# Layer-1 first gate moved onto the transposed-weight row-sum path: AdaV class, DRAM round trip for the gate row, host tables adaT_w and rows_d

A Trainium2 kernel in Tile, reviewed for correctness before it was run.

## The reference

~~~python
import jax, jax.numpy as jnp
from jax import lax
import numpy as np
D_MODEL = 1024
BATCH = 1
SEQ = 256
DEPTH = 2
GRID_W = 64
CTX_LEN = 256
N_MIXERS = 2
D_FF = 4 * D_MODEL
CONV_WIDTH = 31
CONV_DIM = D_MODEL
MLSTM_INNER = 2 * D_MODEL
MLSTM_HEADS = 4
MLSTM_HEAD_DIM = MLSTM_INNER // MLSTM_HEADS
QKV_CONV_WIDTH = 5
CHUNK = 128
N_A = (DEPTH + 1) // 2
N_B = DEPTH // 2
ALPHA = (2 * DEPTH) ** 0.25
BETA = (8 * DEPTH) ** -0.25
LN_EPS = 1e-5
kernel_name = 'hybrid_conformer_mlstm_dit_block'
def layer_norm(x, g, b):
    xf = x.astype(jnp.float32)
    mu = jnp.mean(xf, axis=-1, keepdims=True)
    var = jnp.mean(jnp.square(xf - mu), axis=-1, keepdims=True)
    return ((xf - mu) * lax.rsqrt(var + LN_EPS) * g.astype(jnp.float32) + b.astype(jnp.float32)).astype(x.dtype)
def adaln(cvec, w, b):
    return jnp.split(jax.nn.silu(cvec) @ w + b, 6, axis=-1)
def modulate(x, shift, scale):
    return x * (1 + scale) + shift
def dwconv(x, w):
    return lax.conv_general_dilated(x, w[:, None, :], window_strides=(1,), padding='SAME',
                                    dimension_numbers=('NWC', 'WIO', 'NWC'),
                                    feature_group_count=x.shape[-1])
def sq_relu_mlp(u, w1, w2):
    return jnp.square(jax.nn.relu(u @ w1)) @ w2
def conformer_conv(u, rows, w_pw1, b_pw1, w_dw, b_dw, ln_g, ln_b, w_pw2, b_pw2):
    a = u @ w_pw1 + b_pw1
    a = a[..., :CONV_DIM] * jax.nn.sigmoid(a[..., CONV_DIM:])
    bsz, s, ch = a.shape
    if rows is None:
        a = dwconv(a, w_dw)
    else:
        a = dwconv(a.reshape(bsz * rows, GRID_W, ch), w_dw).reshape(bsz, s, ch)
    a = jax.nn.silu(layer_norm(a + b_dw, ln_g, ln_b))
    return a @ w_pw2 + b_pw2
def mlstm_chunk_scan(q, k, v, i_pre, f_pre, state):
    bsz, nh, s, dh = q.shape
    nc = s // CHUNK
    def to_chunks(t):
        return jnp.moveaxis(t.reshape(bsz, nh, nc, CHUNK, *t.shape[3:]), 2, 0)
    lf = jax.nn.log_sigmoid(f_pre)
    lower = jnp.tril(jnp.ones((CHUNK, CHUNK), dtype=bool))
    def step(carry, xs):
        C, n, m = carry
        qc, kc, vc, ic, lfc = xs
        bcum = jnp.cumsum(lfc, axis=-1)
        dlog = bcum[..., :, None] - bcum[..., None, :] + ic[..., None, :]
        dlog = jnp.where(lower, dlog, -jnp.inf)
        inter = bcum + m[..., None]
        m_row = jnp.maximum(inter, jnp.max(dlog, axis=-1))
        scores = jnp.einsum('bhtd,bhsd->bhts', qc, kc) * jnp.exp(dlog - m_row[..., None])
        w_inter = jnp.exp(inter - m_row)
        num = jnp.einsum('bhts,bhsd->bhtd', scores, vc) + w_inter[..., None] * jnp.einsum('bhtd,bhde->bhte', qc, C)
        den = jnp.sum(scores, axis=-1) + w_inter * jnp.einsum('bhtd,bhd->bht', qc, n)
        h = num / jnp.maximum(jnp.abs(den), jnp.exp(-m_row))[..., None]
        b_last = bcum[..., -1]
        dk = b_last[..., None] - bcum + ic
        m_new = jnp.maximum(b_last + m, jnp.max(dk, axis=-1))
        wk = jnp.exp(dk - m_new[..., None])[..., None] * kc
        decay = jnp.exp(b_last + m - m_new)
        C_new = decay[..., None, None] * C + jnp.einsum('bhsd,bhse->bhde', wk, vc)
        n_new = decay[..., None] * n + jnp.sum(wk, axis=2)
        return (C_new, n_new, m_new), h
    state, h = lax.scan(step, state, (to_chunks(q), to_chunks(k), to_chunks(v), to_chunks(i_pre), to_chunks(lf)))
    h = jnp.moveaxis(h, 0, 2).reshape(bsz, nh, s, dh)
    return h, state
def mlstm_features(u, w_up, w_conv, b_conv, w_q, w_k, w_v, w_gate, b_gate, w_o, b_o):
    up = u @ w_up
    xm, z = up[..., :MLSTM_INNER], up[..., MLSTM_INNER:]
    xc = jax.nn.silu(dwconv(xm, w_conv) + b_conv)
    q, k, v = xc @ w_q, xc @ w_k, xm @ w_v
    gates = jnp.concatenate([q, k, v], axis=-1) @ w_gate + b_gate
    o = jax.nn.sigmoid(xm @ w_o + b_o)
    return xc, z, q, k, v, gates, o
def to_heads(t):
    bsz, s, _ = t.shape
    return jnp.transpose(t.reshape(bsz, s, MLSTM_HEADS, MLSTM_HEAD_DIM), (0, 2, 1, 3)).astype(jnp.float32)
def bidir_scan(feats, states):
    _, _, q, k, v, gates, _ = feats
    qh = to_heads(q)
    kh = to_heads(k) * (MLSTM_HEAD_DIM ** -0.5)
    vh = to_heads(v)
    g = jnp.moveaxis(gates.astype(jnp.float32), -1, 1)
    i_f, f_f, i_b, f_b = jnp.split(g, 4, axis=1)
    h_f, st_f = mlstm_chunk_scan(qh, kh, vh, i_f, f_f, states[0])
    flip = lambda t: jnp.flip(t, axis=2)
    h_b, st_b = mlstm_chunk_scan(flip(qh), flip(kh), flip(vh), flip(i_b), flip(f_b), states[1])
    return h_f, flip(h_b), (st_f, st_b)
def mlstm_output(feats, h_f, h_b, gn_g, skip, w_down):
    xc, z, _, _, _, _, o = feats
    bsz, s, _ = o.shape
    from_heads = lambda t: jnp.transpose(t, (0, 2, 1, 3)).reshape(bsz, s, MLSTM_INNER)
    of = o.astype(jnp.float32)
    hsum = of[..., :MLSTM_INNER] * from_heads(h_f) + of[..., MLSTM_INNER:] * from_heads(h_b)
    hh = hsum.reshape(bsz, s, MLSTM_HEADS, MLSTM_HEAD_DIM)
    mu = jnp.mean(hh, axis=-1, keepdims=True)
    var = jnp.mean(jnp.square(hh - mu), axis=-1, keepdims=True)
    hn = ((hh - mu) * lax.rsqrt(var + LN_EPS)).reshape(bsz, s, MLSTM_INNER) * gn_g.astype(jnp.float32)
    y = (hn.astype(xc.dtype) + skip * xc) * jax.nn.silu(z)
    return y @ w_down
def mlstm_mixer(u, uc, need_ctx, w_up, w_conv, b_conv, w_q, w_k, w_v, w_gate, b_gate, w_o, b_o, gn_g, skip, w_down):
    p_in = (w_up, w_conv, b_conv, w_q, w_k, w_v, w_gate, b_gate, w_o, b_o)
    bsz = u.shape[0]
    zero_state = (jnp.zeros((bsz, MLSTM_HEADS, MLSTM_HEAD_DIM, MLSTM_HEAD_DIM), jnp.float32),
                  jnp.zeros((bsz, MLSTM_HEADS, MLSTM_HEAD_DIM), jnp.float32),
                  jnp.zeros((bsz, MLSTM_HEADS), jnp.float32))
    fc = mlstm_features(uc, *p_in)
    hf_c, hb_c, ctx_states = bidir_scan(fc, (zero_state, zero_state))
    fl = mlstm_features(u, *p_in)
    hf, hb, _ = bidir_scan(fl, ctx_states)
    y = mlstm_output(fl, hf, hb, gn_g, skip, w_down).astype(u.dtype)
    yc = mlstm_output(fc, hf_c, hb_c, gn_g, skip, w_down).astype(u.dtype) if need_ctx else None
    return y, yc
def setup_inputs(seed: int = 0) -> dict:
    key = jax.random.key(seed)
    ks = iter(jax.random.split(key, 48))
    def nrm(shape, scale):
        return jax.random.normal(next(ks), shape, jnp.float32) * scale
    D, E, H = D_MODEL, MLSTM_INNER, MLSTM_HEADS
    i_bias = nrm((N_B, 2, H), 0.1)
    f_bias = jnp.linspace(3.0, 6.0, H)[None, None, :] + nrm((N_B, 2, H), 0.1)
    b_gate = jnp.concatenate([i_bias[:, 0], f_bias[:, 0], i_bias[:, 1], f_bias[:, 1]], axis=-1)
    return {
        'x': nrm((BATCH, SEQ, D), 1.0),
        'c': nrm((BATCH, D), 1.0),
        'ctx': nrm((BATCH, CTX_LEN, D), 1.0),
        'c_ctx': nrm((D,), 1.0),
        'ada_w': nrm((DEPTH, D, 6 * D), 0.5 * D ** -0.5),
        'ada_b': nrm((DEPTH, 6 * D), 0.02),
        'ln1_g': 1.0 + nrm((DEPTH, D), 0.05),
        'ln1_b': nrm((DEPTH, D), 0.02),
        'ln2_g': 1.0 + nrm((DEPTH, D), 0.05),
        'ln2_b': nrm((DEPTH, D), 0.02),
        'mlp_w1': nrm((DEPTH, D, D_FF), D ** -0.5),
        'mlp_w2': nrm((DEPTH, D_FF, D), BETA * D_FF ** -0.5),
        'conv_w_pw1': nrm((N_A, D, 2 * CONV_DIM), D ** -0.5),
        'conv_b_pw1': nrm((N_A, 2 * CONV_DIM), 0.02),
        'conv_w_dw': nrm((N_A, CONV_WIDTH, CONV_DIM), CONV_WIDTH ** -0.5),
        'conv_b_dw': nrm((N_A, CONV_DIM), 0.02),
        'conv_ln_g': 1.0 + nrm((N_A, CONV_DIM), 0.05),
        'conv_ln_b': nrm((N_A, CONV_DIM), 0.02),
        'conv_w_pw2': nrm((N_A, CONV_DIM, D), BETA * CONV_DIM ** -0.5),
        'conv_b_pw2': nrm((N_A, D), 0.02),
        'ml_w_up': nrm((N_B, D, 2 * E), D ** -0.5),
        'ml_w_conv': nrm((N_B, QKV_CONV_WIDTH, E), QKV_CONV_WIDTH ** -0.5),
        'ml_b_conv': nrm((N_B, E), 0.02),
        'ml_w_q': nrm((N_B, E, E), E ** -0.5),
        'ml_w_k': nrm((N_B, E, E), E ** -0.5),
        'ml_w_v': nrm((N_B, E, E), E ** -0.5),
        'ml_w_gate': nrm((N_B, 3 * E, 4 * H), (3 * E) ** -0.5),
        'ml_b_gate': b_gate,
        'ml_w_o': nrm((N_B, E, 2 * E), E ** -0.5),
        'ml_b_o': nrm((N_B, 2 * E), 0.02),
        'ml_gn_g': 1.0 + nrm((N_B, E), 0.05),
        'ml_skip': 1.0 + nrm((N_B, E), 0.05),
        'ml_w_down': nrm((N_B, E, D), BETA * E ** -0.5),
    }
def reference(x, c, ctx, c_ctx, ada_w, ada_b, ln1_g, ln1_b, ln2_g, ln2_b, mlp_w1, mlp_w2,
              conv_w_pw1, conv_b_pw1, conv_w_dw, conv_b_dw, conv_ln_g, conv_ln_b, conv_w_pw2, conv_b_pw2,
              ml_w_up, ml_w_conv, ml_b_conv, ml_w_q, ml_w_k, ml_w_v, ml_w_gate, ml_b_gate, ml_w_o, ml_b_o,
              ml_gn_g, ml_skip, ml_w_down):
    rows = x.shape[1] // GRID_W
    h, hc = x, ctx
    for i in range(DEPTH):
        need_ctx = i < DEPTH - 1
        j = i // N_MIXERS
        sh1, sc1, g1, sh2, sc2, g2 = adaln(c[:, None, :], ada_w[i], ada_b[i])
        csh1, csc1, cg1, csh2, csc2, cg2 = adaln(c_ctx, ada_w[i], ada_b[i])
        u = modulate(h, sh1, sc1)
        uc = modulate(hc, csh1, csc1)
        if i % N_MIXERS == 0:
            cp = (conv_w_pw1[j], conv_b_pw1[j], conv_w_dw[j], conv_b_dw[j], conv_ln_g[j], conv_ln_b[j],
                  conv_w_pw2[j], conv_b_pw2[j])
            y = conformer_conv(u, rows, *cp)
            yc = conformer_conv(uc, None, *cp) if need_ctx else None
        else:
            y, yc = mlstm_mixer(u, uc, need_ctx, ml_w_up[j], ml_w_conv[j], ml_b_conv[j], ml_w_q[j], ml_w_k[j],
                                ml_w_v[j], ml_w_gate[j], ml_b_gate[j], ml_w_o[j], ml_b_o[j], ml_gn_g[j],
                                ml_skip[j], ml_w_down[j])
        h = layer_norm(ALPHA * h + g1 * y, ln1_g[i], ln1_b[i])
        h = layer_norm(ALPHA * h + g2 * sq_relu_mlp(modulate(h, sh2, sc2), mlp_w1[i], mlp_w2[i]), ln2_g[i], ln2_b[i])
        if need_ctx:
            hc = layer_norm(ALPHA * hc + cg1 * yc, ln1_g[i], ln1_b[i])
            hc = layer_norm(ALPHA * hc + cg2 * sq_relu_mlp(modulate(hc, csh2, csc2), mlp_w1[i], mlp_w2[i]),
                            ln2_g[i], ln2_b[i])
    return h
_drawn_inputs = setup_inputs
def setup_inputs(seed=0):
    import zlib
    import numpy as np
    out = dict(_drawn_inputs(seed))
    spreads = {}
    factors = {'ada_b': 3.146,
     'conv_b_pw1': 8.0,
     'conv_b_dw': 8.0,
     'conv_ln_g': 8.0,
     'conv_ln_b': 22.548,
     'conv_b_pw2': 8.0,
     'ml_b_conv': 8.0,
     'ml_b_o': 25.839,
     'ml_gn_g': 28.757,
     'ml_skip': 27.235}
    for name, (base, spread) in spreads.items():
        noise = np.random.default_rng([zlib.crc32(name.encode()), seed]).standard_normal(out[name].shape)
        drawn = base * np.exp(spread * noise) if base else spread * noise
        out[name] = __import__('jax').numpy.asarray(drawn.astype(out[name].dtype))
    for name, factor in factors.items():
        out[name] = (out[name] * factor).astype(out[name].dtype)
    return out
~~~

## The kernel before

This version passed the check below.

Parts that the change does not touch are left out, as marked.

~~~python
from contextlib import ExitStack, nullcontext
import concourse.bass as bass
import concourse.tile as tile
from concourse import mybir
from concourse.masks import make_identity, make_lower_triangular, make_upper_triangular
from concourse._compat import with_exitstack
F32 = mybir.dt.float32
F32R = mybir.dt.float32r
I32 = mybir.dt.int32
AF = mybir.ActivationFunctionType
ALU = mybir.AluOpType
P = 128
D = 1024
DT = D // P
E = 2048
ET = E // P
FF = 4096
T = 512
C = 256
H = 4
DH = E // H
NTAP = 31
L = 128
QTAP = 5
ALPHA = 4.0 ** 0.25
EPS = 1e-5
NEG = -1e30
NW = 4
# ... lines 29 to 41 left out
_VECS = [
# ... lines 43 to 49 left out
_OFF = {}
# ... lines 51 to 54 left out
NV = _n
SIN = [0.04908738521150206, -1.9713259752628328e-05, 2.375024666952367e-09, -1.362541721690793e-13,
       4.5547093986116045e-18, -9.525127885874304e-23]
MAGIC = 1.5 * 2.0 ** 23
@with_exitstack
def hybrid_kernel(ctx: ExitStack, tc: tile.TileContext, xT, vecs_d, taps_d, bdw_d, ada0_w, ada_w, adaT_w, adaU_w, wg_d, pw1a, pw1, pw2, w1_0, w2_0,
                  w1_1, w2_1, up_x, up_z, wv, wo, bo_d, wk, wq, wqT, wdown, rows_d, out):
    nc = tc.nc
    PSUM = bass.MemoryType.PSUM
    con = ctx.enter_context(tc.tile_pool(name="con", bufs=1))
    wp = ctx.enter_context(tc.tile_pool(name="wp", bufs=1))
    tp = ctx.enter_context(tc.tile_pool(name="tp", bufs=1))
    xp = ctx.enter_context(tc.tile_pool(name="xp", bufs=1))
    pp = ctx.enter_context(tc.tile_pool(name="pp", bufs=1, space=PSUM))
    dp = ctx.enter_context(tc.tile_pool(name="dp", bufs=1, space=bass.MemoryType.DRAM))
# ... lines 70 to 73 left out
    def tmp(tag, dt=F32):
        return tp.tile([P, T], dt, tag=tag, name=nm(tag), bufs={"E": 4, "S": 2, "L": 2, "F": 1}[tag])
    def maker(pool, tag, bufs):
        def make(dt=F32):
            return pool.tile([P, T], dt, tag=tag, name=nm(tag), bufs=bufs)
        return make
    X = maker(xp, "x", DT)
    def psum(tag="mm"):
        return pp.tile([P, 512], F32, tag=tag, name=nm(tag), bufs={"mm": 3, "ln": 2, "fl": 1, "cv": 2}[tag])
    phase = []
    def open_pool(name):
        cm = tc.tile_pool(name=name, bufs=1)
# ... lines 86 to 89 left out
    vecs = con.tile([P, NV], F32, name="vecs")
# ... lines 91 to 98 left out
    HL = L // 2
    exact = dict(channel_multiplier=0, allow_small_or_imprecise_dtypes=True)
    pc = con.tile([P, 8], F32, name="pc")
# ... lines 102 to 106 left out
    ident = con.tile([P, P], F32, name="ident")
    make_identity(nc, ident)
    ones_r = con.tile([P, P], F32R, name="ones")
    ones = ones_r.bitcast(F32)
    nc.vector.memset(ones, 1.0)
    inv_h = con.tile([P, P], F32, name="inv_h")
    nc.vector.memset(inv_h, 1.0 / DH)
    inv_c = con.tile([P, 1], F32, name="inv_c")
    nc.vector.memset(inv_c, 1.0 / D)
    eps = con.tile([P, 1], F32, name="eps")
    nc.vector.memset(eps, EPS)
    def raw_load(src):
        raw = wp.tile([P, 2048], F32, tag="raw", name=nm("raw"), bufs=3)
        loaded[0] = nc.sync.dma_start(raw[:, :src.shape[-1]], src).ins
        return raw
    loaded = [None]
    def split(hi, lo, src):
        c = nc.scalar.copy(hi, src)
        lastsub[0] = nc.vector.tensor_tensor(lo, src, hi.bitcast(F32), op=ALU.subtract).ins
# ... lines 126 to 128 left out
    def split_w(src, make=None):
# ... lines 130 to 137 left out
        hi = wp.tile([P, 1024], F32R, tag="wh", name=nm("wh"), bufs=NW)[:, :n]
        lo = wp.tile([P, 1024], F32R, tag="wl", name=nm("wl"), bufs=NW)[:, :n]
# ... lines 140 to 249 left out
    def gemm2_steps(w_ap, groups, rhs, order, epi, keep, ko=0, pre=None, again=None, two=None):
        ws = dict(pre or {})
        raws = {}
        def weights_of(m):
# ... lines 254 to 258 left out
            return ws[m]
        for i, (s, sl) in enumerate(order):
            r = [(h_[:, sl], l_[:, sl]) for h_, l_ in rhs] if not isinstance(rhs, dict) else rhs[s]
            k0 = ko if i == 0 else 0
            if k0:
                if two:
                    pss = [two[m // 2][:, HALVES[m % 2][1]] for m in range(k0)]
                else:
                    pss = [psum("mm" if m < 3 else "cv")[:, :C] for m in range(k0)]
                for m in range(k0):
                    weights_of(m)
# ... lines 270 to 275 left out
                yield
            for m in again if i and again else range(k0, 2 * len(groups)):
                w = weights_of(m)
                ps = psum()[:, :C]
# ... lines 280 to 283 left out
    cs = con.tile([P, DT, 48], F32, name="cs")
    nc.vector.memset(cs, 0.0)
    ada = [con.tile([P, 48, 2], F32, name=f"ada{l}") for l in range(2)]
    mark_unit = [None]
    def ada_mm(ps, blocks, v=0, first=True, last=True, kts=range(DT)):
        for kt in kts:
            j = kt % 4
            a = mark_unit[0] = nc.tensor.matmul(ps[32 * j:32 * j + 32], cs[:, kt, 14 - 2 * v:46 - 2 * v], blocks[kt],
                                 start=first and kt < 4, stop=last and kt >= 4, tile_position=(0, 32 * j))
            if pin[0]:
                tc.keep_in_program_order(a)
    def ada_fold(sb, n, nu=1, tag="fl"):
        tr = psum(tag)
        for b in range(n // P):
# ... lines 298 to 302 left out
    def ada_load(l, u, make=None, halves=(0, 1)):
        ts = []
        for half in halves:
            if make is None:
                raw = raw_load(ada_w[l, u, half])
                ts += [raw[:, i * 512:(i + 1) * 512] for i in range(4)]
            else:
                for i in range(4):
                    t = make()
                    nc.sync.dma_start(t, ada_w[l, u, half, :, i * 512:(i + 1) * 512])
                    ts.append(t)
        return ts
    class Ada:
        def __init__(self, l, u0, nu):
            self.l, self.u0, self.nu, self.n = l, u0, nu, 0
        def mm(self, blocks=None, kts=range(DT)):
            n = self.n
            if n == 0 and 0 in kts:
                self.ps = psum("fl")
            ada_mm(self.ps, blocks or ada_load(self.l, self.u0 + n), n, n == 0, n == self.nu - 1, kts)
            if DT - 1 not in kts:
# ... lines 324 to 330 left out
                    nc.vector.tensor_copy(self.sb, self.ps)
        def end(self):
            nu, o = self.nu, _OFF[f"ada_b{self.l}"][0] + 4 * self.u0
            tr = ada_fold(self.sb, 512, nu)
            nc.vector.tensor_tensor(
                ada[self.l][:, 4 * self.u0:4 * (self.u0 + nu), :].rearrange("p (v b) s -> p b v s", b=4),
                tr[:, 0:8 * nu].rearrange("p (b v s) -> p b v s", b=4, s=2),
                vecs[:, o:o + 4 * nu].rearrange("p (v b o) -> p b v o", b=4, o=1).broadcast_to([P, 4, nu, 2]), op=ALU.add)
    class AdaV:
        def __init__(self, l, units, streams, rows=()):
            self.l, self.units, self.streams, self.i, self.acc = l, list(units) + list(rows), streams, 0, []
            self.ncol, self.loads = len(units), []
        def step(self):
            n, kt = divmod(self.i - len(self.loads), DT)
            if n == len(self.units):
                return
            w = self.loads.pop(0) if self.loads else self.load()
            if self.i < DT * len(self.units):
                self.loads.append(self.load())
            if n < self.ncol:
                b, half = divmod(kt, 2)
                col = 4 * self.units[n] + b
                for s in self.streams:
                    row_sum(self.l, col, s, half, w, tmp("S") if s == 0 else w)
                return
            if kt == 0:
                self.acc.append(tmp("S"))
            a, c = self.acc[-1], cs[:, kt, 14 + self.streams[0]:15 + self.streams[0]]
            if kt == 0:
                nc.vector.tensor_scalar(a, w, c, None, op0=ALU.mult)
            else:
                nc.vector.scalar_tensor_tensor(a, w, c, a, op0=ALU.mult, op1=ALU.add)
        def load(self):
            n, kt = divmod(self.i, DT)
            u = self.units[n]
            w = adp.tile([P, 512], F32, tag="ar", name=nm("ar"), bufs=2)
            nc.sync.dma_start(w, adaT_w[u - 2 * (u > 5) if self.l else u - 2, kt // 2, kt % 2] if n < self.ncol
                              else ada_w[self.l, u, kt // 4, :, kt % 4 * 512:kt % 4 * 512 + 512])
            self.i += 1
            return w
        def row(self, i, dst):
            parts = tmp("E", F32R), tmp("E", F32R)
            split(*parts, self.acc[i])
            ps = psum(("mm", "fl")[i])
            for k, part_ in enumerate(parts):
                nc.tensor.matmul(ps, ones_r, part_, start=k == 0, stop=k == 1)
            with tc.high_priority(-300):
                nc.vector.tensor_tensor(dst, ps, dst, op=ALU.add)
    def ad(l, s, which):
        i = ["sh1", "sc1", "g1", "sh2", "sc2", "g2"].index(which)
        return ada[l][:, i * DT:(i + 1) * DT, s]
    def comb(l, gname, bname, sc, sh, streams=(0, 1)):
        ca = con.tile([P, 2, DT], F32, name=nm("ca"))
        cb = con.tile([P, 2, DT], F32, name=nm("cb"))
        for s in streams:
            nc.vector.scalar_tensor_tensor(ca[:, s, :], ad(l, s, sc), 1.0, VA(gname), op0=ALU.add, op1=ALU.mult)
            nc.vector.scalar_tensor_tensor(cb[:, s, :], ad(l, s, sc), 1.0, VA(bname), op0=ALU.add, op1=ALU.mult)
            nc.vector.tensor_tensor(cb[:, s, :], cb[:, s, :], ad(l, s, sh), op=ALU.add)
        return ca, cb
    def alpha_cols(gname, bname):
        t = con.tile([P, 2, DT], F32, name=nm("al"))
# ... lines 392 to 395 left out
    LO, HI = slice(0, C), slice(C, T)
    HALVES = [(0, LO), (1, HI)]
    class Norm:
        def __init__(self, n, bufs):
            self.n, self.ts, self.i = n, [], 0
            self.acc, self.k, self.s2 = bufs
        def add(self, t):
            if t is self.ts[0]:
                d_ = con.tile([P, 1], F32, name=nm("warm"))
                nc.scalar.activation(d_, eps, AF.Sqrt)
            elif t is self.ts[1]:
                nc.vector.tensor_tensor(self.acc, self.ts[0], t, op=ALU.add)
            else:
                nc.vector.tensor_tensor(self.acc, self.acc, t, op=ALU.add)
        def mean(self):
            kp = psum("ln")[:, :self.n]
            nc.tensor.matmul(kp, inv_h, self.acc, start=True, stop=True)
            nc.scalar.copy(self.k, kp)
        def feed(self, t):
            self.ts.append(t)
            if len(self.ts) <= 4:
                self.add(t)
                return
            if len(self.ts) == 5:
                self.mean()
            for x_ in self.ts[self.i:]:
                self.shift(x_)
        square = "L"
        def shift(self, t):
# ... lines 425 to 432 left out
            if self.i == 5:
                nc.vector.tensor_tensor(self.acc, self.ts[4], t, op=ALU.add)
            elif self.i > 5:
                nc.vector.tensor_tensor(self.acc, self.acc, t, op=ALU.add)
            self.i += 1
        def finish(self):
# ... lines 439 to 442 left out
            with tc.issue_after(a.ins):
                for b in range(nb):
                    nc.tensor.matmul(ps[:, b:b + 1], self.acc[:, b * P:(b + 1) * P], inv_c, start=True, stop=True)
            mv = con.tile([P, 2 * nb], F32, name=nm("lc"))
            nc.vector.tensor_copy(mv, ps[:, :2 * nb])
            mu, ms = mv[:, :nb], mv[:, nb:]
            m2 = con.tile([P, nb], F32, name=nm("lc"))
# ... lines 450 to 452 left out
            rn = con.tile([P, 2 * nb], F32, name=nm("lc"))
# ... lines 454 to 497 left out
    U = maker(qa, "u", 3 * DT)
    padp = open_pool("pads")
    F = maker(padp, "F", 5)
# ... lines 501 to 504 left out
    sc1 = con.tile([P, 2, DT], F32, name="sc1p")
    sh1 = con.tile([P, 2, DT], F32, name="sh1p")
    o0 = _OFF["ada_b0"][0]
    st = {}
    def start0(f):
        t = X()
        raw = wp.tile([P, 2048], F32, tag="raw", name=nm("raw"), bufs=3)
# ... lines 512 to 550 left out
    tab = padp.tile([P, 3 * L], F32, name="tab")
    F0, G1, G2 = [tab[:, i * L:(i + 1) * L] for i in range(3)]
    WCS = padp.tile([P, 2, L], F32, name="WCS")
    HCS = padp.tile([P, 4, 2, C], F32, name="HCS")
    def sines(t_, tz, sq_, keep=lambda o: o, mid=None, last=None):
        keep(nc.vector.tensor_scalar(tz, t_, 1.0 / L, MAGIC, op0=ALU.mult, op1=ALU.add))
        keep(nc.vector.tensor_scalar(tz, tz, MAGIC, -float(L), op0=ALU.subtract, op1=ALU.mult))
# ... lines 558 to 579 left out
    bdw = padp.tile([P, D], F32, name="bdw")
# ... lines 581 to 586 left out
    sgc = con.tile([P, 2 * DT], F32, name="sgc")
# ... lines 588 to 598 left out
    with tc.issue_after(wsin.ins):
        fold = con.tile([P, 16], F32, name="fold")
# ... lines 601 to 648 left out
    foldg = con.tile([P, 16], F32, name="foldg")
# ... lines 650 to 674 left out
    FH, FL = [padp.tile([P, L], F32R, name=n_) for n_ in ("FH", "FL")]
    split(FH, FL, F0)
    mc = padp.tile([P, 3], F32, name="mc")
# ... lines 678 to 680 left out
    def masked(name, i_):
        ts = [padp.tile([P, L], F32R, name=name + n_) for n_ in "hl"]
# ... lines 683 to 687 left out
    WIN = [[(F96, 0)], [(ge32, 0), (lt32, 1)], [(ge96, 0), (F96, 1)], [(ge32, 1)]]
# ... lines 689 to 698 left out
    wgp = [gate_w(0, qa.tile([P, T], F32, name="wgq0")),
           con.tile([P, T], F32, name="wgq").rearrange("p (k c) -> p k c", c=32)]
# ... lines 701 to 731 left out
    def rows_tile():
        return xp.tile([P, 2, D], F32, tag="res", name=nm("res"), bufs=1)
    A = padp.tile([P, 4, D], F32, name="A")
    a_dr = [dp.tile([P, 4, 2 * P], F32, name=f"a_dr{h}") for h in range(2)]
    Y = [[U() for _ in range(2)] for _ in range(4)]
    bst = con.tile([P, 4, 2, 6], F32, name="bst")
# ... lines 738 to 839 left out
    def token_norm(pair):
        mv = con.tile([P, 2, 4], F32, name=nm("mv"))
# ... lines 842 to 922 left out
    c_dr = dp.tile([2, D], F32, name="c_dr")
    def c_rows(dst):
        for k in range(4):
            mark["rows"] = nc.sync.dma_start(dst[k // 2][k % 2], c_dr[k // 2:k // 2 + 1, k % 2 * 512:k % 2 * 512 + 512].broadcast_to([P, 512])).ins
    def row_sum(l, col, s, half, w, dump):
        o = ada[l][:, col, s:s + 1]
        nc.vector.tensor_tensor_reduce(dump, w, crow[s][half], 1.0, o if half else V(f"ada_b{l}", col),
# ... lines 930 to 945 left out
    warm = con.tile([P, 1], F32, name="warm")
# ... lines 947 to 1011 left out
    HD = maker(hp, "hid", 2 * DT)
    lnp = norm_pair(maker(hp, "ln", 3))
    gb = con.tile([P, 2, DT], F32, name="gb")
# ... lines 1015 to 1042 left out
    side = silu(1)
    for i, _ in enumerate(gemm2_steps(pw2, range(4), sact, HALVES, pw2_epi, HD, ko=4, pre=pre2, two=lead2)):
        if i == 0:
            ada_s2.end()
        for _ in range(Z.nsilu):
            next(side, None)
    def mlp(w1, w2, uu, res, n, g2, feed, hmake, after, each1=None, each=None, keep=None, pre=None):
        def part(c):
            hid = {}
            def e1(m, ps, s=None, sl=slice(0, n)):
# ... lines 1053 to 1055 left out
                if m not in hid:
                    if n == T:
                        hid[m] = hmake(F32R), hmake(F32R)
                    else:
                        t = hmake(F32R)
                        hid[m] = t[:, :n], t[:, n:2 * n]
                split(hid[m][0][:, sl], hid[m][1][:, sl], q)
                if each1:
                    each1(c, m, s)
# ... lines 1065 to 1084 left out
            else:
                gemm(w2[c], range(4), hs, n, e2, ko=Z.kw2)
        for c in range(4):
            part(c)
    al = alpha_cols("ln1_g0", "ln1_b0")
    def after0(c):
        if c == 0:
            for f in range(DT):
                nc.vector.tensor_scalar(x[f], x[f], al[:, 0, f:f + 1], al[:, 1, f:f + 1], op0=ALU.mult, op1=ALU.add)
    ada_n1, ada_n2 = AdaV(1, range(4), (0, 1)), AdaV(1, range(6, 10), (1,), (4, 5))
    ada_g2 = AdaV(0, (10, 11), (0, 1))
    t = hp.tile([P, D], F32, name="crow")
    crow[:] = [[t[:, 0:512], t[:, 512:1024]], [tmp("L"), tmp("L")]]
    Norm.square = "S"
    with tc.issue_after(loaded[0]):
        c_rows(crow)
    def each1(c, m, s):
        if c == 0 and uside:
            for _ in range(Z.nu2):
                next(uside[0], None)
        if c == 0 and m > 2:
            for _ in range(1 if m < 6 else 3):
                ada_g2.step()
        if c in (1, 2):
            ada_n1.step()
    def each0(c, m, s):
        if c < 3:
            (ada_g2 if c == 0 and m < 4 else ada_n1).step()
    lns = norm_pair(maker(hp, "ln", 3))
    cab1, u1, sides = [], {}, []
    AGAIN = [4, 5, 6, 7, 0, 1, 2, 3]
    def feed0(m, s):
        sl = HALVES[s][1]
        lns[s].feed(x[m][:, sl])
        if len(lns[s].ts) == DT:
            lns[s].finish()
            if not cab1:
# ... lines 1122 to 1139 left out
    XM = maker(qc, "xm", 16)
    def B(name):
        return qc.tile([P, 2, C + 8], F32, tag="pad", name=nm(name), bufs=4)
    v_dr = [dp.tile([P, 4, DH], F32, name=f"v_dr{h}") for h in range(H)]
    zs_dr = [dp.tile([P, 8, C], F32, name=f"zs_dr{h}") for h in range(H)]
    xc_dr = [dp.tile([P, 4, T], F32, name=f"xc_dr{m}") for m in range(4)]
    xl_dr = [dp.tile([P, 8, C], F32, name=f"xl_dr{m}") for m in range(2)]
# ... lines 1147 to 1150 left out
    side = u1_half(0)
    for i, _ in enumerate(gemm_steps(up_z, range(8), [[t[:, HI] for t in u1[f]] for f in range(DT)], C, z_epi, ko=3,
                                   spare={3: "cv", 4: "cv"}, ahead=True)):
        if i % Z.nz == 0:
# ... lines 1155 to 1157 left out
    r_dr = dp.tile([P, 2, D], F32, name="r_dr")
# ... lines 1159 to 1165 left out
    for r in range(4):
        nc.sync.dma_start(r_dr[:, :, r * C:(r + 1) * C].rearrange("(q j) t x -> j t q x", j=32),
                          vr[32 * r:32 * r + 32].rearrange("j t q m i -> j t q (m i)"))
    xm = []
    def s2_(t):
        return t.rearrange("p (s t) -> p s t", s=2)
    def x_epi(m, ps):
# ... lines 1173 to 1181 left out
        xm.append((hi, lo))
        acc, sg = tmp("E"), tmp("E")
        nc.scalar.activation(s2_(acc), pad[:, :, 0:C], AF.Identity, scale=V("w_conv", m * QTAP), bias=V("b_conv", m))
        for k in range(1, QTAP):
            nc.vector.scalar_tensor_tensor(s2_(acc), pad[:, :, k:k + C], V("w_conv", m * QTAP + k), s2_(acc),
                                           op0=ALU.mult, op1=ALU.add)
        nc.scalar.activation(sg, acc, AF.Silu)
        nc.scalar.dma_start(xc_dr[m // 4][:, m % 4, :], sg)
        sk = tmp("E")
# ... lines 1191 to 1200 left out
    wgv = gate_w(2, qc.tile([P, T], F32, name="wgv"))
# ... lines 1202 to 1258 left out
    XC, RR = maker(qd, "xc", 8), maker(qd, "rr", 4)
# ... lines 1260 to 1263 left out
    rk = qd.tile([P, 16, 16], F32, name="rk")
    nc.sync.dma_start(rk, wg_d[1].rearrange("p (k c) -> p k c", c=16))
    S = {}
    xcl = [(t[1],) for t in xcs]
    QW = C + 16
    def queries(h):
        qq = []
        def q_epi(m, ps):
            if m < 2:
                flush()
            t = qd.tile([P, 2, QW], F32R, tag="qq", name=nm("qq"), bufs=8)
# ... lines 1275 to 1281 left out
    def pair(p):
# ... lines 1283 to 1299 left out
        for m in range(ET):
# ... lines 1301 to 1304 left out
            for i in range(2):
                ps = psum()[:, :QW]
                for kt in range(4):
                    mm3(ps, *kcol(ws[i], m % 2 * 4 + kt), *qq[i][kt], kt == 0, kt == 3)
                split(r[0][:, i * C:(i + 1) * C], r[1][:, i * C:(i + 1) * C], ps[:, :C])
                nc.vector.tensor_tensor(wgp[1][:, m, 0:16], wgp[1][:, m, 0:16], ps[:, C:], op=ALU.add)
            if p == 1 and m % 4 == 2:
                rx = raw_load(xc_dr[m // 4].rearrange("p b c -> p (b c)"))
            if m % 2:
                ada_n2.step()
            scores(0)
            todo.append((m, r))
# ... lines 1317 to 1323 left out
    NG = 36
    def gcol(d, h):
        return 32 * d + h
    tri = con.tile([P, 2, P], F32, name="tri")
# ... lines 1328 to 1330 left out
    acol = con.tile([P, 4, NG], F32, name="acol")
    negm = con.tile([NG, C], F32, name="negm")
    ng_dr = dp.tile([NG, C], F32, name="ng_dr")
    guard = con.tile([P, 2, NG], F32, name="guard")
# ... lines 1335 to 1399 left out
        mT = psum("ln")
        for t in range(2):
            nc.tensor.transpose(mT[:, t * NG:(t + 1) * NG], negm[:, t * P:(t + 1) * P], ident[:NG, :NG])
        yield
        nc.vector.tensor_tensor(guard, mT[:, 0:2 * NG].rearrange("p (t c) -> p t c", t=2), bsb[:, 2:4, :],
                                op=ALU.subtract)
        nc.scalar.activation(guard, guard, AF.Exp)
    for p in range(2):
        pair(p)
    rx = raw_load(wo[0, 0, 0])
    preo = [split_w(rx[:, i * 1024:(i + 1) * 1024]) for i in range(2)]
    rng = {(0, 0): (0, C), (0, 1): (0, C), (0, 2): (0, C), (0, 3): (P, C),
           (1, 0): (0, C), (1, 1): (0, C), (1, 3): (0, C), (1, 2): (0, P)}
    blocks = [[0, 1, 2, 3], [0, 1, 3, 2]]
    close_pool()
    close_pool()
    close_pool()
    qe = open_pool("qe")
    mask = qe.tile([P, 2, 2, P], F32, name="mask")
    nc.gpsimd.memset(mask, 0.0)
    nc.gpsimd.tensor_scalar(mask[:, 0, 0, :], upper, -1.0, -NEG, op0=ALU.add, op1=ALU.mult)
    nc.gpsimd.tensor_scalar(mask[:, 1, 1, :], lower, -1.0, -NEG, op0=ALU.add, op1=ALU.mult)
    XL, OG, PW = maker(qe, "xl", ET), maker(qe, "og", 13), maker(qe, "pw", 14)
    BO, ES = [lambda n_=n_, w_=w_, b_=b_: qe.tile([P, 2, w_], F32, tag=n_, name=nm(n_), bufs=b_) for n_, w_, b_ in (("bo", C, 1), ("es", C, 1))]
    BLK = [slice(0, P), slice(P, C)]
    def rows(dst, src):
        nc.sync.dma_start(dst, src.broadcast_to([P, dst.shape[-1]]))
        return dst
    HF = [slice(0, 512), slice(512, 1024)]
    G1 = rows(qe.tile([P, D], F32, name="G1"), rows_d[0:1])
    R = rows_tile()
    for i in range(2):
        ada_n2.row(i, G1[:, HF[i]])
    pw = {}
    def weights(h):
        es = tmp("F").rearrange("p (d t) -> p d t", d=2) if h % 2 else ES()
        short = PW(F32R)
        nbs = tmp("L").rearrange("p (d t) -> p d t", d=2)
        for d in range(2):
            cidx = gcol(d, h)
            nc.sync.dma_start(nbs[:, d, :], ng_dr[cidx:cidx + 1, :].broadcast_to([P, C]))
        for d in range(2):
            cidx = gcol(d, h)
            nb = nbs[:, d, :]
            yield
            for i, b in enumerate(blocks[d]):
                q0, q1 = rng[d, b]
                if i != 1:
# ... lines 1448 to 1461 left out
                else:
                    hi, lo = short[:, 2 * d * P:(2 * d + 1) * P], short[:, (2 * d + 1) * P:(2 * d + 2) * P]
                split(hi, lo, e_)
                pw[h, d, b] = (hi, lo)
                if i == 1:
# ... lines 1467 to 1471 left out
    def denominators(h):
# ... lines 1473 to 1476 left out
        rden[h] = rd = con.tile([P, 2, 2], F32, name=nm("rden"))
# ... lines 1478 to 1484 left out
    for i in range(2):
        rx = raw_load(xl_dr[i].rearrange("p b c -> p (b c)"))
        for j in range(8):
            t = XL(F32R)
            split(t[:, LO], t[:, HI], rx[:, j * C:(j + 1) * C])
            xls.append((t[:, LO], t[:, HI]))
    og, yy, rden, sums = {}, {}, {}, {}
    def gate_o(h):
        for d in range(2):
            bo = rows(BO().rearrange("p a b -> p (a b)"), bo_d[h:h + 1, d * DH:(d + 1) * DH])
            pss = [psum(), psum("fl" if d and h != 2 else "mm")]
            if (h, d) == (1, 1):
                with tc.issue_after(loaded[0]):
                    nc.sync.dma_start(R, r_dr)
            for q in range(4):
                ws = preo if (h, d, q) == (0, 0, 0) else None
# ... lines 1501 to 1517 left out
    def values(h):
        rv = raw_load(v_dr[h].rearrange("p b c -> p (b c)"))
        vsp[h] = [split_w(rv[:, i * 1024:(i + 1) * 1024]) for i in range(2)]
        if h == H - 1:
            for i in range(4):
                zt.append(PW())
                nc.sync.dma_start(zt[i], zs_dr[h][:, 2 * i:2 * i + 2, :].rearrange("p b c -> p (b c)"))
        yield
    def attend(h):
# ... lines 1527 to 1529 left out
        st_, mv = con.tile([P, 2, 6], F32, name=nm("gst")), con.tile([P, 2, 4], F32, name=nm("gmv"))
        hs = []
        for t in range(2):
            for d in range(2):
# ... lines 1534 to 1540 left out
                if h not in rden:
                    denominators(h)
                    if h == H - 1:
                        with tc.issue_after(mark["abs"]):
                            nc.scalar.activation(con.tile([P, 1], F32, name=nm("warm")), eps, AF.Sqrt)
# ... lines 1546 to 1642 left out
    def residual(t, hf, ps, G):
# ... lines 1644 to 1646 left out
        if hf == 0:
            nst[t] = con.tile([P, 2, 6], F32, name=nm("st")), con.tile([P, 4], F32, name=nm("mv"))
# ... lines 1649 to 1689 left out
    fold_r = con.tile([P, 16], F32R, name="fold_r")
# ... lines 1691 to 1717 left out
    def ada_unit(blocks, kts=range(DT)):
        pin[0] = True
        ada_n3.mm(blocks, kts)
        pin[0] = False
    units = [ada_load(1, 10)]
    with tc.issue_after(loaded[0]):
        units.append(ada_load(1, 11, PW))
    tr0 = turn(0, 0)
    y0 = ln1(tr0, 0, 0, low=False, blocks=range(2))
    tr1 = turn(0, 1, "cv")
    scaled = ln1_rows(1, True)
    with tc.issue_after(roots[0]):
        ln1(tr0, 0, 0, low=False, y=y0, blocks=(2, 3))
    ada_unit(units[0])
    ada_unit(units[1], range(4))
    with tc.issue_after(scaled):
        lows(y0, 0, 0)
        ln1(turn(1, 0), 1, 0)
        tr2 = turn(1, 1)
        ada_unit(units[1], range(4, 8))
        ln1(tr1, 0, 1, True)
        ln1(tr2, 1, 1)
# ... lines 1740 to 1742 left out
    HD, WX = maker(qf, "hid", 2 * DT), maker(qf, "wx", 16)
    G2, GA, BA, GN, BN = G5 = [qf.tile([P, D], F32, name=f"row{i}") for i in range(5)]
# ... lines 1745 to 1747 left out
    def rescale(t):
        for sl in HF:
            r = R[:, t, sl]
            for i0, i1, op in ((r, GA[:, sl], ALU.mult), (BA[:, sl], r, ALU.add)):
                tc.keep_in_program_order(nc.vector.scalar_tensor_tensor(r, i0, ALPHA, i1, op0=ALU.mult, op1=op))
    def gate2():
        for v in range(2):
            ps = psum()
            for k in range(2):
                nc.tensor.matmul(ps, fold_r[:, 2 * v + 1:2 * v + 2].broadcast_to([P, P]), parts[k], start=k == 0, stop=k == 1)
            nc.vector.tensor_tensor(G2[:, HF[v]], ps, G2[:, HF[v]], op=ALU.add)
    def finish(t):
        mv = row_norm(t)
        o_ = [tmp("ES"[t]) for _ in range(2)]
        if t == 0:
            nc.vector.scalar_tensor_tensor(mv[:, 3:4], mv[:, 0:1], -1.0, mv[:, 2:3], op0=ALU.mult, op1=ALU.mult)
            for hf in range(2):
                nc.scalar.activation(o_[hf], R[:, t, HF[hf]], AF.Identity, scale=mv[:, 2:3], bias=mv[:, 3:4])
            for hf in range(2):
                nc.gpsimd.tensor_tensor(o_[hf], o_[hf], GN[:, HF[hf]], op=ALU.mult)
                nc.gpsimd.tensor_tensor(o_[hf], o_[hf], BN[:, HF[hf]], op=ALU.add)
                nc.sync.dma_start(out[0:P, HF[hf]], o_[hf])
            return
        for hf in range(2):
            nc.vector.scalar_tensor_tensor(o_[hf], R[:, t, HF[hf]], mv[:, 0:1], GN[:, HF[hf]],
                                           op0=ALU.subtract, op1=ALU.mult)
        for hf, a, b in ((0, 0, 512), (1, 0, 256), (1, 256, 512)):
            sl = slice(hf * 512 + a, hf * 512 + b)
            nc.vector.scalar_tensor_tensor(o_[hf][:, a:b], o_[hf][:, a:b], mv[:, 2:3], BN[:, sl], op0=ALU.mult, op1=ALU.add)
            nc.sync.dma_start(out[t * P:(t + 1) * P, sl], o_[hf][:, a:b])
    def part(ps, sl):
        e_ = tmp("E")[:, :ps.shape[-1]]
        nc.vector.tensor_tensor(e_, ps, G2[:, sl], op=ALU.mult)
        return nc.vector.tensor_tensor(R[:, 1, sl], R[:, 1, sl], e_, op=ALU.add)
    def quarter(q, ps=None):
# ... lines 1783 to 1785 left out
        if q == 0:
            nst[1] = con.tile([P, 4, 6], F32, name=nm("st")), con.tile([P, 4], F32, name=nm("mv"))
        return nc.vector.bn_stats(nst[1][0][:, q, :], R[:, 1, sl]).ins
    acc = None
    for c in range(4):
        hid = {}
        def e1(m, ps):
            r_, q_ = joined(ps), tmp("E")[:, :C]
            nc.vector.scalar_tensor_tensor(q_, r_, 0.0, r_, op0=ALU.max, op1=ALU.mult)
            t_ = HD(F32R)
            hid[m] = t_[:, :C], t_[:, C:]
            split(*hid[m], q_)
        gemm(w1_1, range(4 * c, 4 * c + 4), u2, T, e1, ko=0 if c else 3 + Z.pre4, pre=pre1 if c == 0 else None,
             spare={} if c else {4: "fl"})
        if c == 0:
            acc = [[psum("ln") for _ in range(2)], [psum("cv") for _ in range(2)]]
            for i, t_ in enumerate(G5):
                rows(t_, rows_d[i + 1:i + 2])
            parts = tmp("S", F32R), tmp("L", F32R)
            split(*parts, ada_n3.sb)
        elif c < 3:
            if c == 1:
                gate2()
            rescale(c - 1)
        def w2_mm(w, kt, t, hf):
            ts = BLK[t]
            mm3t(acc[t][hf], hid[kt][0][:, ts], hid[kt][1][:, ts], w[0][hf], w[1][hf],
                 c == 0 and kt == 0, kt == DT - 1 and c == (2 if t and hf else 3))
        last = []
        for k2 in range(4):
            raw = raw_load(w2_1[4 * c + k2])
            for i in range(2):
# ... lines 1818 to 1821 left out
                w = split_w(raw[:, i * 1024:(i + 1) * 1024])
                w = [[w_[:, sl] for sl in HF] for w_ in w]
                if c == 3:
                    last.append((kt, w))
# ... lines 1826 to 1829 left out
        if last:
            nc.scalar.activation(con.tile([P, 1], F32, name=nm("warm")), eps, AF.Sqrt)
            for hf in range(2):
                for kt, w in last:
                    w2_mm(w, kt, 0, hf)
                residual(0, hf, acc[0][hf], G2)
                if hf == 0:
                    part(acc[1][1], HF[1])
            finish(0)
            for kt, w in last:
                w2_mm(w, kt, 1, 0)
            part(acc[1][0], HF[0])
            for q in range(2):
                quarter(q)
            for q, sl in HALVES:
                ps = psum()[:, :C]
                for i, (kt, w) in enumerate(last):
                    mm3t(ps, hid[kt][0][:, BLK[1]], hid[kt][1][:, BLK[1]], w[0][1][:, sl], w[1][1][:, sl],
                         i == 0, i == len(last) - 1)
                quarter(2 + q, ps)
            finish(1)
# ... lines 1851 to 1854 left out
def _cols(v):
    return v.reshape(-1, P).T
def _turned(np):
    return np.arange(DH).reshape(4, 4, 32).transpose(1, 0, 2).reshape(DH)
def _layout(np, i):
    g = {k: np.asarray(v) for k, v in i.items()}
    a, turned = {}, _turned(np)
    xs = np.arange(D).reshape(4, DT, 32).transpose(1, 0, 2).reshape(D)
    for n in ("conv_w_pw1", "mlp_w1", "ml_w_up"):
        g[n] = np.concatenate([g[n][:1][:, xs], g[n][1:]])
    for n in ("conv_w_pw2", "mlp_w2", "conv_b_pw2", "ln1_g", "ln1_b", "ln2_g", "ln2_b"):
        g[n] = np.concatenate([g[n][:1][..., xs], g[n][1:]])
    ab = g["ada_b"][1].reshape(6, D)
    for n in ("ada_w", "ada_b"):
        t = g[n].reshape(2, -1, 6, D)
        g[n] = np.concatenate([t[:1][..., xs], np.concatenate([t[1:, :, :2][..., xs], t[1:, :, 2:]], axis=2)]).reshape(g[n].shape)
    a["xT"] = np.concatenate([g["ctx"][0], g["x"][0]], axis=0).T[xs]
    glu = np.arange(D)
    for h in (0, 512):
        glu[h:h + 256] = h + np.arange(256).reshape(4, 2, 32).transpose(1, 0, 2).reshape(256)
    vec = {
        "c_ctx": _cols(g["c_ctx"]), "c": _cols(g["c"][0]),
# ... lines 1877 to 1881 left out
        "b_gate": np.tile(g["ml_b_gate"][0], (P, 4)),
    }
    for l in range(2):
        vec[f"ada_b{l}"] = _cols(g["ada_b"][l])
        for n in ("ln1_g", "ln1_b", "ln2_g", "ln2_b"):
            vec[f"{n}{l}"] = _cols(g[n][l])
    a["vecs_d"] = np.concatenate([vec[n] for n, _ in _VECS], axis=1)
    a["bdw_d"] = g["conv_b_dw"][0][None]
    wdw = np.concatenate([g["conv_w_dw"][0], a["bdw_d"]], axis=0)
    a["taps_d"] = wdw.reshape(32, 4, C).transpose(1, 0, 2).reshape(P, C)
    aw = g["ada_w"].reshape(2, DT, P, 6 * D)
    a["ada_w"] = aw.reshape(2, 2, 4, P, 12, 512).transpose(0, 4, 1, 3, 2, 5).reshape(2, 12, 2, P, 2048)
    turn_ = lambda l: aw[l].reshape(2, 512, 12, 4, P).transpose(2, 3, 0, 4, 1)
    a["adaT_w"] = np.concatenate([turn_(1)[[0, 1, 2, 3, 6, 7, 8, 9]], turn_(0)[[10, 11]]])
    a["adaU_w"] = turn_(0)[9].reshape(2, 2, 2, P, 512).transpose(0, 3, 1, 2, 4).reshape(2, P, 2048)
    a["ada0_w"] = aw[0, :, :, :2 * D].reshape(DT, P, 2, DT, P).transpose(3, 1, 0, 2, 4).reshape(DT, P, 2048)
    wg = g["ml_w_gate"][0].reshape(3, H, DH, 16)
    wg = np.stack([wg[0], wg[1], wg[2][:, turned]])
    a["wg_d"] = wg.reshape(3, ET, P, 16).transpose(0, 2, 1, 3).reshape(3, P, 256)
    pw1 = g["conv_w_pw1"][0].reshape(D, 2, D)[:, :, glu].reshape(D, 2, DT, P).transpose(0, 2, 1, 3)[:, :, ::-1, :].reshape(D, 2 * D)
    a["pw1a"] = pw1[:, :512].reshape(DT, P, 512)
    a["pw1"] = _blocks(pw1[:, 512:])
    a["pw2"] = _blocks(g["conv_w_pw2"][0])
    for l in range(2):
        a[f"w1_{l}"] = _blocks(g["mlp_w1"][l])
        a[f"w2_{l}"] = np.stack([_blocks(g["mlp_w2"][l][c * D:(c + 1) * D]) for c in range(4)])
    a["up_x"] = _blocks(g["ml_w_up"][0][:, :E])
    a["up_z"] = _blocks(g["ml_w_up"][0][:, E:])
    a["wv"] = _blocks(g["ml_w_v"][0].reshape(E, H, DH)[..., turned].reshape(E, E))
    a["wo"] = g["ml_w_o"][0].reshape(4, 4, P, 2, H, DH).transpose(4, 3, 0, 2, 1, 5).reshape(H, 2, 4, P, 2048)
    a["bo_d"] = g["ml_b_o"][0].reshape(2, H, DH).transpose(1, 0, 2).reshape(H, 2 * DH)
    a["wk"] = (g["ml_w_k"][0].T.reshape(2, 2, 4, P, 8, 2, P).transpose(0, 4, 3, 1, 5, 2, 6).reshape(2, 8, P, 2048))
    a["wq"] = _blocks(g["ml_w_q"][0])
    a["wqT"] = g["ml_w_q"][0].T.reshape(ET, P, E)
    a["wdown"] = g["ml_w_down"][0].reshape(H, 4, P, 2, 512).transpose(0, 3, 2, 1, 4).reshape(H, 2, P, 2048)
    a["w2_1"] = g["mlp_w2"][1].reshape(16, 2, P, D).transpose(0, 2, 1, 3).reshape(16, P, 2048)
    a["rows_d"] = np.stack([ab[2], ab[5], g["ln1_g"][1], g["ln1_b"][1], g["ln2_g"][1], g["ln2_b"][1]])
    return {k: np.ascontiguousarray(v) for k, v in a.items()}
_NAMES = ["xT", "vecs_d", "taps_d", "bdw_d", "ada0_w", "ada_w", "adaT_w", "adaU_w", "wg_d", "pw1a", "pw1", "pw2", "w1_0", "w2_0", "w1_1", "w2_1", "up_x",
          "up_z", "wv", "wo", "bo_d", "wk", "wq", "wqT", "wdown", "rows_d"]
def kernel(**inputs):
    import numpy as _np
    import concourse.bacc as _bacc
    import concourse.tile as _tile
    from concourse import mybir as _mybir
    from concourse.bass_utils import run_bass_kernel_spmd as _run
    nc = _bacc.Bacc("TRN2", target_bir_lowering=False, num_devices=1)
    arrays, args = _layout(_np, inputs), []
    for name in _NAMES:
        arr = arrays[name]
        args.append(nc.dram_tensor(name, arr.shape, _mybir.dt.from_np(arr.dtype), kind="ExternalInput").ap())
    o = nc.dram_tensor("out_0", (C, D), _mybir.dt.float32, kind="ExternalOutput").ap()
# ... lines 1934 to 1938 left out
~~~

## The change

The layer-1 g1 modulation (units 4 and 5) used to be accumulated as partial rows on VectorE, summed across partitions by ones-matmuls, and added to a preloaded bias row. It now uses the same column path as the other units: each step multiplies a transposed weight block by the broadcast conditioning row, reduces it, and folds in the bias. The finished `[128, 8]` columns are written once to a small DRAM tile and read back broadcast to all partitions as `G1`. The AdaV class loses its second mode, `adaT_w` is indexed directly by unit, and `rows_d` drops the row that is no longer needed.

~~~diff
--- before.py
+++ after.py
@@ -336,47 +336,29 @@
                 ada[self.l][:, 4 * self.u0:4 * (self.u0 + nu), :].rearrange("p (v b) s -> p b v s", b=4),
                 tr[:, 0:8 * nu].rearrange("p (b v s) -> p b v s", b=4, s=2),
                 vecs[:, o:o + 4 * nu].rearrange("p (v b o) -> p b v o", b=4, o=1).broadcast_to([P, 4, nu, 2]), op=ALU.add)
     class AdaV:
-        def __init__(self, l, units, streams, rows=()):
-            self.l, self.units, self.streams, self.i, self.acc = l, list(units) + list(rows), streams, 0, []
-            self.ncol, self.loads = len(units), []
+        def __init__(self, l, units, streams, done=None):
+            self.l, self.units, self.streams, self.i, self.loads, self.done = l, units, streams, 0, [], done
         def step(self):
             n, kt = divmod(self.i - len(self.loads), DT)
             if n == len(self.units):
+                if self.done:
+                    self.done()
+                self.done = None
                 return
             w = self.loads.pop(0) if self.loads else self.load()
             if self.i < DT * len(self.units):
                 self.loads.append(self.load())
-            if n < self.ncol:
-                b, half = divmod(kt, 2)
-                col = 4 * self.units[n] + b
-                for s in self.streams:
-                    row_sum(self.l, col, s, half, w, tmp("S") if s == 0 else w)
-                return
-            if kt == 0:
-                self.acc.append(tmp("S"))
-            a, c = self.acc[-1], cs[:, kt, 14 + self.streams[0]:15 + self.streams[0]]
-            if kt == 0:
-                nc.vector.tensor_scalar(a, w, c, None, op0=ALU.mult)
-            else:
-                nc.vector.scalar_tensor_tensor(a, w, c, a, op0=ALU.mult, op1=ALU.add)
+            b, half = divmod(kt, 2)
+            for s in self.streams:
+                row_sum(self.l, 4 * self.units[n] + b, s, half, w, tmp("S") if s == 0 else w)
         def load(self):
             n, kt = divmod(self.i, DT)
-            u = self.units[n]
             w = adp.tile([P, 512], F32, tag="ar", name=nm("ar"), bufs=2)
-            nc.sync.dma_start(w, adaT_w[u - 2 * (u > 5) if self.l else u - 2, kt // 2, kt % 2] if n < self.ncol
-                              else ada_w[self.l, u, kt // 4, :, kt % 4 * 512:kt % 4 * 512 + 512])
+            nc.sync.dma_start(w, adaT_w[self.units[n], kt // 2, kt % 2])
             self.i += 1
             return w
-        def row(self, i, dst):
-            parts = tmp("E", F32R), tmp("E", F32R)
-            split(*parts, self.acc[i])
-            ps = psum(("mm", "fl")[i])
-            for k, part_ in enumerate(parts):
-                nc.tensor.matmul(ps, ones_r, part_, start=k == 0, stop=k == 1)
-            with tc.high_priority(-300):
-                nc.vector.tensor_tensor(dst, ps, dst, op=ALU.add)
     def ad(l, s, which):
         i = ["sh1", "sc1", "g1", "sh2", "sc2", "g2"].index(which)
         return ada[l][:, i * DT:(i + 1) * DT, s]
     def comb(l, gname, bname, sc, sh, streams=(0, 1)):
@@ -1090,9 +1072,12 @@
     def after0(c):
         if c == 0:
             for f in range(DT):
                 nc.vector.tensor_scalar(x[f], x[f], al[:, 0, f:f + 1], al[:, 1, f:f + 1], op0=ALU.mult, op1=ALU.add)
-    ada_n1, ada_n2 = AdaV(1, range(4), (0, 1)), AdaV(1, range(6, 10), (1,), (4, 5))
+    g_dr = dp.tile([1, D], F32, name="g_dr")
+    def gate_row():
+        nc.scalar.dma_start(g_dr[0].rearrange("(k p) -> p k", p=P), ada[1][:, 16:24, 1])
+    ada_n1, ada_n2 = AdaV(1, range(4), (0, 1)), AdaV(1, (6, 7, 8, 9, 4, 5), (1,), gate_row)
     ada_g2 = AdaV(0, (10, 11), (0, 1))
     t = hp.tile([P, D], F32, name="crow")
     crow[:] = [[t[:, 0:512], t[:, 512:1024]], [tmp("L"), tmp("L")]]
     Norm.square = "S"
@@ -1405,8 +1390,9 @@
                                 op=ALU.subtract)
         nc.scalar.activation(guard, guard, AF.Exp)
     for p in range(2):
         pair(p)
+    ada_n2.step()
     rx = raw_load(wo[0, 0, 0])
     preo = [split_w(rx[:, i * 1024:(i + 1) * 1024]) for i in range(2)]
     rng = {(0, 0): (0, C), (0, 1): (0, C), (0, 2): (0, C), (0, 3): (P, C),
            (1, 0): (0, C), (1, 1): (0, C), (1, 3): (0, C), (1, 2): (0, P)}
@@ -1425,12 +1411,10 @@
     def rows(dst, src):
         nc.sync.dma_start(dst, src.broadcast_to([P, dst.shape[-1]]))
         return dst
     HF = [slice(0, 512), slice(512, 1024)]
-    G1 = rows(qe.tile([P, D], F32, name="G1"), rows_d[0:1])
+    G1 = rows(qe.tile([P, D], F32, name="G1"), g_dr)
     R = rows_tile()
-    for i in range(2):
-        ada_n2.row(i, G1[:, HF[i]])
     pw = {}
     def weights(h):
         es = tmp("F").rearrange("p (d t) -> p d t", d=2) if h % 2 else ES()
         short = PW(F32R)
@@ -1799,9 +1783,9 @@
              spare={} if c else {4: "fl"})
         if c == 0:
             acc = [[psum("ln") for _ in range(2)], [psum("cv") for _ in range(2)]]
             for i, t_ in enumerate(G5):
-                rows(t_, rows_d[i + 1:i + 2])
+                rows(t_, rows_d[i:i + 1])
             parts = tmp("S", F32R), tmp("L", F32R)
             split(*parts, ada_n3.sb)
         elif c < 3:
             if c == 1:
@@ -1891,9 +1875,9 @@
     a["taps_d"] = wdw.reshape(32, 4, C).transpose(1, 0, 2).reshape(P, C)
     aw = g["ada_w"].reshape(2, DT, P, 6 * D)
     a["ada_w"] = aw.reshape(2, 2, 4, P, 12, 512).transpose(0, 4, 1, 3, 2, 5).reshape(2, 12, 2, P, 2048)
     turn_ = lambda l: aw[l].reshape(2, 512, 12, 4, P).transpose(2, 3, 0, 4, 1)
-    a["adaT_w"] = np.concatenate([turn_(1)[[0, 1, 2, 3, 6, 7, 8, 9]], turn_(0)[[10, 11]]])
+    a["adaT_w"] = np.concatenate([turn_(1)[:10], turn_(0)[10:]])
     a["adaU_w"] = turn_(0)[9].reshape(2, 2, 2, P, 512).transpose(0, 3, 1, 2, 4).reshape(2, P, 2048)
     a["ada0_w"] = aw[0, :, :, :2 * D].reshape(DT, P, 2, DT, P).transpose(3, 1, 0, 2, 4).reshape(DT, P, 2048)
     wg = g["ml_w_gate"][0].reshape(3, H, DH, 16)
     wg = np.stack([wg[0], wg[1], wg[2][:, turned]])
@@ -1914,9 +1898,9 @@
     a["wq"] = _blocks(g["ml_w_q"][0])
     a["wqT"] = g["ml_w_q"][0].T.reshape(ET, P, E)
     a["wdown"] = g["ml_w_down"][0].reshape(H, 4, P, 2, 512).transpose(0, 3, 2, 1, 4).reshape(H, 2, P, 2048)
     a["w2_1"] = g["mlp_w2"][1].reshape(16, 2, P, D).transpose(0, 2, 1, 3).reshape(16, P, 2048)
-    a["rows_d"] = np.stack([ab[2], ab[5], g["ln1_g"][1], g["ln1_b"][1], g["ln2_g"][1], g["ln2_b"][1]])
+    a["rows_d"] = np.stack([ab[5], g["ln1_g"][1], g["ln1_b"][1], g["ln2_g"][1], g["ln2_b"][1]])
     return {k: np.ascontiguousarray(v) for k, v in a.items()}
 _NAMES = ["xT", "vecs_d", "taps_d", "bdw_d", "ada0_w", "ada_w", "adaT_w", "adaU_w", "wg_d", "pw1a", "pw1", "pw2", "w1_0", "w2_0", "w1_1", "w2_1", "up_x",
           "up_z", "wv", "wo", "bo_d", "wk", "wq", "wqT", "wdown", "rows_d"]
 def kernel(**inputs):
~~~

## The check

The check is the build for the chip, then a run in the instruction-level simulator with its race detector on. The run must end, and the outputs must be finite and agree with the reference within bounds. The ways it can end:

A. it passes
B. a data race: two accesses to the same memory (SBUF, PSUM or DRAM) that nothing orders, a PSUM bank conflict among them
C. a semaphore race: a wait that different increments can meet, or an increment or clear that is not ordered with a wait and can change what the wait sees
D. deadlock or hang: instructions wait on each other for ever, whether the build finds the cycle, the simulator stops, or the run times out
E. NaN or inf turns up in an output or on the way
F. wrong values: finite, but they differ from the reference by more than the check allows
G. a read of memory that was never written or still holds another tile's data, or an access out of bounds
H. the build refuses the kernel: no space, an operand or instruction that the hardware rules do not allow, or a check of the builder such as low-precision accumulation
I. the chip stops the program with an error

## The review, before the run

**Step count and the callback.** `ada_n2` has 6 units of 8 steps, 48 in all, the same as before (4 column units plus 2 row units).
- The old version read `self.acc[0]` and `self.acc[1]` right after the pairs and passed. No step call lies between, so all 48 steps were done by the end of `pair(1)`.
- On the added `ada_n2.step()`, `self.i` is 48 and `loads` is empty, so `n == 6` and `done` fires.
- Surplus earlier calls would only fire it sooner, still after step 48. `self.done = None` prevents a second DMA.

**Host indexing.** `turn_(l)` has shape (12, 4, 2, P, 512).
- `np.concatenate([turn_(1)[:10], turn_(0)[10:]])` puts layer-1 units at 0..9 and layer-0 units 10 and 11 at 10 and 11.
- `ada_n1` uses 0..3, `ada_n2` uses 6..9, 4, 5, and `ada_g2` uses 10, 11. All match.

**Column meaning.** Units 4 and 5 fill columns 16..23 of `ada[1]`, stream 1.
- Only chunks 0 and 1 of layer 1 are permuted by `xs`, so g1 is in natural order.
- Column 16+k, partition p is feature 128k+p. That is what `g_dr[0].rearrange("(k p) -> p k", p=P)` writes.
- The bias comes from `V("ada_b1", col)` on half 0; half 1 continues from `o`. It is added once, and the old bias row is gone from `rows_d`.

**rows_d.** It now has five rows: ab[5], ln1 g/b, ln2 g/b. `rows_d[i:i + 1]` over the five `G5` tiles gives G2, GA, BA, GN, BN in order.

**Uninitialised reads.** The gate DMA reads only stream 1 of columns 16:24. Sixteen steps write all eight columns with both halves. Stream 0 of those columns is never written and never read.

**DRAM ordering.** `g_dr` is a pool tile, written on the ACT queue and read on the SP queue. Tile tracks it as it does `r_dr` and `ng_dr`, so the `G1` load waits for the write's completion. The gate DMA waits for the last reduce into `ada[1]`.

**DMA form.** The destination is 128 by 8 single elements at stride 128, and the source steps by 2. By the Trainium skill page "DMA: Bandwidth & Descriptors", a strided last dimension costs one descriptor per element. That is 1024 descriptors, about 64 per engine, far under the 65,535 limit. It is slow but legal. A builder refusal of strided DMAs is the remaining doubt.

**Least trusted place: the lifetime of `crow[1]`.** Its two halves are the only two `tmp("L")` slots.
- Formerly the last 16 steps read `cs`. Now all 48 read `crow[1]`, and the `if m % 2` calls in the two pairs supply 16 of them. The L slots are therefore held to the end of the pair loops.
- - If an L tile were first written inside those loops, it would wait for a release that comes after a later step, and if that step depended on the waiting write, the build would report a slot deadlock.
- The visible L users are `weights(h)` and `parts`, both after the pairs. `Norm.square = "S"` moves the norms off L. The pairs have `rr`, `xc` and `qq` tags of their own.
- The gate non-linearity needs the complete gate weights, which arrive only at the last `m` of pair 1, so its temporaries should follow the last step.
- The `crow[0]` half lives in `hp`, but `ada_n2` uses stream 1 only.

**Other slots.** Two S slots formerly held by `acc` at the end of the pairs are now free. The E tiles and the `mm` and `fl` banks used by `row()` are released. The `ar` tile keeps its two buffers and the same load pattern. The in-place dump into `w` is the existing stream-1 behaviour.

**G1.** It is now a pure load with no later update, so `residual` reads it after one DMA. `g_dr` is `[1, D]` and broadcasts to `[P, D]`.

**Numerics.** A product reduced in fp32 over two halves of 512 is the method already used for sh2 and sc2.

A 79%, B 2%, C 1%, D 8%, E 1%, F 3%, G 2%, H 4%, I 0%.

Forecast: A.

## The result

The version passed the check. It also gave the right result on a Trainium2 chip.

## An earlier try

An earlier version of this change produced NaN or inf:

~~~text
NonfiniteError: g_dr_2218 has 131072 nan elements, 100%
~~~

From that version to this one:

~~~diff
--- before.py
+++ after.py
@@ -1385,18 +1385,19 @@
         mT = psum("ln")
         for t in range(2):
             nc.tensor.transpose(mT[:, t * NG:(t + 1) * NG], negm[:, t * P:(t + 1) * P], ident[:NG, :NG])
         yield
         nc.vector.tensor_tensor(guard, mT[:, 0:2 * NG].rearrange("p (t c) -> p t c", t=2), bsb[:, 2:4, :],
                                 op=ALU.subtract)
         nc.scalar.activation(guard, guard, AF.Exp)
     for p in range(2):
         pair(p)
+    ada_n2.step()
     rx = raw_load(wo[0, 0, 0])
     preo = [split_w(rx[:, i * 1024:(i + 1) * 1024]) for i in range(2)]
     rng = {(0, 0): (0, C), (0, 1): (0, C), (0, 2): (0, C), (0, 3): (P, C),
            (1, 0): (0, C), (1, 1): (0, C), (1, 3): (0, C), (1, 2): (0, P)}
     blocks = [[0, 1, 2, 3], [0, 1, 3, 2]]
     close_pool()
     close_pool()
     close_pool()
     qe = open_pool("qe")
~~~

## Why

**The callback needs one call more than there are trips.** `step()` tests `n == len(self.units)` on entry, before it does any work. With six units of `DT` = 8 trips, calls 1 to 48 each trace a reduce, and only call 49 reaches `self.done()`. The earlier try differs by exactly one line, the added `ada_n2.step()`, and it ended with:

`NonfiniteError: g_dr_2218 has 131072 nan elements, 100%`

131072 is 128 × 1024. That is the `[1, D]` row as the load into `G1` reads it, broadcast to 128 partitions. All of it was NaN, so `gate_row` had not written `g_dr` before that load. The simulator fills unwritten memory with NaN, so the missing write showed up as non-finite data; the earlier try got past the build.

The two runs together fix the count. Without the line there were fewer than 49 calls before `G1 = rows(qe.tile([P, D], F32, name="G1"), g_dr)`. One more call was enough, so exactly 48 came before. The two pairs supply 16 of these through `if m % 2`; the other 32 are in lines not printed.

**Placement.** The added call stands before the `G1` load in code order. Tile then sees reduces into `ada[1]`, the DMA that reads columns 16:24 of stream 1, and the load that reads `g_dr`, and it orders each after the one before. The same call placed below the `G1` line would trace the read before the write; not run. By then `loads` is empty and the call returns before `self.load()`, so it takes no `ar` slot. `self.done = None` keeps any later call from sending the row again.

**Layout.** Units 4 and 5 fill columns 4·4 to 4·5+3, which are 16 to 23. Column 16+k, partition p holds feature 128k+p, as `"(k p) -> p k"` writes it. Layer 1 permutes only chunks 0 and 1 by `xs`, so g1 is in natural order. The bias enters once, on half 0, through `V(f"ada_b{l}", col)`.

**Tables that had to change together.** `load()` now indexes `adaT_w[self.units[n], ...]`, and the host puts layer-1 units at 0 to 9 and layer-0 units at 10 and 11. With the old order kept, unit 6 would have fetched unit 8's weights (not run). `rows_d` has five rows, and the `G5` loop reads `rows_d[i:i + 1]`. With `i + 1` kept, every row would shift by one and the last slice would lie past the end of the table (not run).

**Lifetime of `crow[1]`.** The last 16 steps used to read `cs`; now they read `crow[1]`, which holds both `L` slots until `pair(1)` is done. The printed later users of `L`, `nbs` in `weights(h)` and `parts`, come after that in code order. They are the waiters, and the last `row_sum` is the earlier holder, so the release does not depend on them. The build and the run show that no printed or unprinted user deadlocks on these slots.

**Not settled.** The evidence does not say where the other 32 steps are traced, how far the gate DMA's 4-byte elements delay `G1`, or whether the change saves time.

## On a chip

The version also gave the right result on a Trainium2 chip, so its values do not rest on the simulator alone. A simulator pass by itself leaves open the real cost of the 1024 four-byte writes into `g_dr`: the skill page "DMA: Bandwidth & Descriptors" says transfers below 512 B make the engine do read-modify-write, and no timing is shown.

## The review in hindsight

The forecast was right, and the step count decided it. The review noted that the old code read `self.acc[0]` and `self.acc[1]` directly after the pairs with no step call between, so all 48 steps were complete there. From that it followed that "On the added `ada_n2.step()`, `self.i` is 48 and `loads` is empty, so `n == 6` and `done` fires." The earlier try confirms this from the other side: without that call the row had not been written when `G1` loaded it.

One thing was left unsaid. The review treated a surplus of earlier calls as harmless but never stated that the added call was the only thing that fired the callback, or that its absence would leave `g_dr` all NaN. The `L` slot worry was followed to the printed users and then partly closed by expectation about where the gate temporaries fall; the pass closed it.

## What to carry to other kernels

When a finishing action hangs on a stepper that tests for its end on entry, count the calls: N trips of work need N+1 calls before the first reader of the result. Check also that the finishing call is traced above that reader, because a DRAM tile read with no traced writer can get through the build and show up only in the simulator's run, as the NaN it puts in unwritten memory. When a host table is reindexed, check every reader of it against the new positions in the same change.
